# A change to a kernel

A Trainium2 kernel in Tile. Each change is traced through the code before it is run; then its result is given, and at the end why.

## The inputs

From the reference program:

~~~python
D_MODEL = 1024
BATCH = 1
SEQ = 1024
DEPTH = 2
N_MIXERS = 2
N_A_LAYERS = (DEPTH + 1) // 2
N_B_LAYERS = DEPTH // 2
DN_HEADS = 8
DN_HEAD_DIM = 128
DN_KEY = DN_HEADS * DN_HEAD_DIM
DN_VAL = DN_HEADS * DN_HEAD_DIM
DN_QKV = 2 * DN_KEY + DN_VAL
DN_IN = DN_QKV + DN_VAL + 2 * DN_HEADS
DN_CONV = 4
DN_CHUNK = 64
CF_CH = D_MODEL
CF_KERNEL = 31
FF_DIM = 4 * D_MODEL
ALPHA = (2.0 * DEPTH) ** 0.25
BETA_INIT = (8.0 * DEPTH) ** -0.25
N_MOD = 6
LN_EPS = 1e-5
RMS_EPS = 1e-6
L2_EPS = 1e-6
kernel_name = "hybrid_gdn_conformer_deepnorm_adaln"
_drawn_inputs = setup_inputs
def setup_inputs(seed: int = 0) -> dict:
    key = jax.random.key(seed)
    ks = jax.random.split(key, 24)
    nrm = jax.random.normal
    f32 = jnp.float32
    x = nrm(ks[0], (BATCH, SEQ, D_MODEL), f32)
    c = nrm(ks[1], (BATCH, D_MODEL), f32)
    ada_w = nrm(ks[2], (DEPTH, D_MODEL, N_MOD * D_MODEL), f32) * (0.1 * D_MODEL ** -0.5)
    ada_b = nrm(ks[3], (DEPTH, N_MOD * D_MODEL), f32) * 0.01
    ln_g = 1.0 + 0.01 * nrm(ks[4], (DEPTH, 2, D_MODEL), f32)
    ln_b = 0.01 * nrm(ks[5], (DEPTH, 2, D_MODEL), f32)
    dn_w_in = nrm(ks[6], (N_A_LAYERS, D_MODEL, DN_IN), f32) * D_MODEL ** -0.5
    dn_conv_w = nrm(ks[7], (N_A_LAYERS, DN_CONV, DN_QKV), f32) * DN_CONV ** -0.5
    dn_a_log = jnp.log(jax.random.uniform(ks[8], (N_A_LAYERS, DN_HEADS), f32, 1.0, 16.0))
    dt = jnp.exp(jax.random.uniform(ks[9], (N_A_LAYERS, DN_HEADS), f32, float(np.log(1e-3)), float(np.log(1e-1))))
    dn_dt_bias = dt + jnp.log(-jnp.expm1(-dt))
    dn_norm_w = 1.0 + 0.01 * nrm(ks[10], (N_A_LAYERS, DN_HEAD_DIM), f32)
    dn_w_out = nrm(ks[11], (N_A_LAYERS, DN_VAL, D_MODEL), f32) * (BETA_INIT * DN_VAL ** -0.5)
    cf_w_in = nrm(ks[12], (N_B_LAYERS, D_MODEL, 2 * CF_CH), f32) * D_MODEL ** -0.5
    cf_dw_w = nrm(ks[13], (N_B_LAYERS, CF_KERNEL, CF_CH), f32) * CF_KERNEL ** -0.5
    cf_dw_b = 0.01 * nrm(ks[14], (N_B_LAYERS, CF_CH), f32)
    cf_ln_g = 1.0 + 0.01 * nrm(ks[15], (N_B_LAYERS, CF_CH), f32)
    cf_ln_b = 0.01 * nrm(ks[16], (N_B_LAYERS, CF_CH), f32)
    cf_w_out = nrm(ks[17], (N_B_LAYERS, CF_CH, D_MODEL), f32) * (BETA_INIT * CF_CH ** -0.5)
    ff_w1 = nrm(ks[18], (DEPTH, D_MODEL, FF_DIM), f32) * D_MODEL ** -0.5
    ff_w2 = nrm(ks[19], (DEPTH, FF_DIM, D_MODEL), f32) * (BETA_INIT * FF_DIM ** -0.5)
    return {"x": x, "c": c, "ada_w": ada_w, "ada_b": ada_b, "ln_g": ln_g, "ln_b": ln_b,
            "dn_w_in": dn_w_in, "dn_conv_w": dn_conv_w, "dn_a_log": dn_a_log,
            "dn_dt_bias": dn_dt_bias, "dn_norm_w": dn_norm_w, "dn_w_out": dn_w_out,
            "cf_w_in": cf_w_in, "cf_dw_w": cf_dw_w, "cf_dw_b": cf_dw_b, "cf_ln_g": cf_ln_g,
            "cf_ln_b": cf_ln_b, "cf_w_out": cf_w_out, "ff_w1": ff_w1, "ff_w2": ff_w2}
def setup_inputs(seed=0):
    import zlib
    import numpy as np
    out = dict(_drawn_inputs(seed))
    spreads = {}
    factors = {'ada_b': 4.273,
     'ln_g': 2.77,
     'dn_norm_w': 36.327,
     'cf_dw_b': 8.0,
     'cf_ln_g': 64.0,
     'cf_ln_b': 64.0,
     'ln_b': 6.63}
    for name, (base, spread) in spreads.items():
        noise = np.random.default_rng([zlib.crc32(name.encode()), seed]).standard_normal(out[name].shape)
        drawn = base * np.exp(spread * noise) if base else spread * noise
        out[name] = __import__('jax').numpy.asarray(drawn.astype(out[name].dtype))
    for name, factor in factors.items():
        out[name] = (out[name] * factor).astype(out[name].dtype)
    return out
~~~

## The kernel

This version passes the check below. Parts that the changes do not touch are left out, as marked.

~~~python
from contextlib import ExitStack
import numpy as np
import concourse.bass as bass
import concourse.tile as tile
from concourse import mybir
from concourse._compat import with_exitstack
F32 = mybir.dt.float32
F32R = mybir.dt.float32r
AF = mybir.ActivationFunctionType
ALU = mybir.AluOpType
PSUM = bass.MemoryType.PSUM
DRAM = bass.MemoryType.DRAM
P = 128
D = 1024
S = 1024
KT = D // P
HALF = 512
NH = 8
NCH = S // P
NC2 = NCH // 2
CONV = 4
CFK = 31
FF = 4096
ALPHA = 4.0 ** 0.25
LN_EPS = 1e-5
RMS_EPS = 1e-6
L2_EPS = 1e-6
NB = 16
SKEW1 = 7
W_LEAD = (2.2, 0.95, 0.75)
ADA_AT = (-1.0, 0.6)
ADA_DENSE = 14
UP_AT = (0.02, 0.1, 0.2, 0.3)
RES_AT = (0.05,)
CF_AT = (0.02, 0.15, 0.25)
TAP = (0.23, 0.23)
TOK_AT = (0.0, 0.1, 0.15, 0.3)
ROWS_AT = (0.0, 0.1)
BACK_AT = (0.0, 0.12, 0.25, 0.35, 0.45, 0.6)
LN = {'ln00_0': (0.2, 0.6, 3.1, 4.3, 0.35), 'ln00_1': (0.3, 0.6, 3.1, 4.3, 0.35), 'ln01_0': (0.3, 0.6, 3.1, 4.3, 0.35), 'ln01_1': (0.3, 0.6, 3.1, 4.3, 0.35), 'lncf0': (0.1, 0.6, 3.1, 4.3, 0.35), 'lncf1': (0.1, 0.6, 3.1, 4.3, 0.35), 'ln10_0': (0.3, 0.6, 3.1, 4.3, 0.35), 'ln10_1': (0.3, 0.6, 3.1, 4.3, 0.35)}
EACH = ((7, 5, 5, 5, 5, 5, 5, 5), (0, 0, 0, 0, 8, 7, 7, 7))
COVER = (7, 14, 7)
LAST_AT = ((0.3, 0.4, 0.45, 0.6, 1.0, 1.1), (1.1, 1.2, 1.25, 1.4, 1.8, 1.9), (1.9, 2.0, 2.05, 2.2, 2.6, 2.7), (2.7, 2.8, 2.85, 3.0, 3.4, 3.5))
FIN_AT = ((0.1, 0.2, 0.25, 0.4, 0.7, 1.0), (0.25, 0.35, 0.4, 0.55, 0.85, 1.15), (-0.95, -0.85, 0.1, 0.2, 0.5, 0.6), (-0.85, -0.75, 0.2, 0.3, 0.6, 0.7))
W_HI = 0.02
W_LO = 0.37
CONV_AT = (0.02, 0.04, 0.207, 0.29, 0.33)
PREP_AT = (0.0, 0.03, 0.05, 0.12, 0.14, 0.17, 0.22, 0.25, 0.38, 0.41, 0.46, 0.49, 0.52)
DECAY_AT = (0.5, 0.95, 1.04)
SUB_AT = 0.15
INV_AT = (0.05, 0.12, 0.155, 0.2178, 0.2528, 0.3156, 0.3506, 0.4133, 0.4483, 0.5111, 0.5461, 0.6089, 0.6439, 0.7067, 0.7417, 0.8044, 0.8394, 0.9022, 0.9372)
SCAN_AT = (0.0, 0.035, 0.0833, 0.1183, 0.1667, 0.2017, 0.25, 0.285, 0.3333, 0.3683, 0.4167, 0.4517, 0.5, 0.535, 0.5833, 0.6183, 0.6667, 0.7017, 0.75, 0.785, 0.8333, 0.8683, 0.9167, 0.9517)
OUT_AT = (0.04, 0.2, 0.6, 0.63)
Z_AT = 0.03
DNO_AT = 0.03
OG_AT = 4.65
LATE_AT = (19.2, 19.8)
G0_AT = (-0.87, -0.86, -0.85, -0.83, -0.8, 0.85, 0.88, 0.9, 0.95)
FIRST_AT = ((-1.0, -0.96, -0.92, -0.88, -0.84), (-0.88, -0.84, -0.8, -0.76, -0.72), (-0.76, -0.72, -0.68, -0.64, -0.6), (-0.64, -0.6, -0.56, -0.52, -0.48), (-0.52, -0.48, -0.44, -0.4, -0.36), (-0.4, -0.36, -0.32, -0.28, -0.24), (-0.28, -0.24, -0.2, -0.16, -0.12))
W_FIRST = ((-0.8, -0.392, -0.252),)
H0_AT = (0.5, 1.5, 2.3, 2.8, 3.5, 4.5, 5.5, 6.2)
G1_AT = (0.02, 0.05, 0.1, 0.14, 0.2, 0.24, 0.64, 0.7, 0.75, 0.8)
PLAN = {0: (3, 0, ()), 1: (1, 2, ()), 2: (1, 2, ()), 3: (0, 3, ()), 4: (3, 1, ()), 16: (0, 2, ()), 17: (0, 2, (3,)), 18: (0, 0, (6, 0, 4, 7, 1))}
C_ADAB = 0
C_LNG = C_ADAB + 96
C_LNB = C_LNG + 32
C_CONV = C_LNB + 32
C_NORM = C_CONV + 96
C_DW = C_NORM + 1
C_DWB = C_DW + 8 * CFK
C_CG = C_DWB + 8
C_CB = C_CG + 8
NCOLS = C_CB + 8
K_ID = 0
K_TRI = 1
K_STR = 2
K_LOW = 3
NCONST = 4
CONSTW = NCONST * P + NB * NB + 8
_mark = lambda s: None
@with_exitstack
def tile_hybrid(ctx, tc, xT, c, adaT, cols, rows, gates, w_gate, w_first, w_dn, w_dno, w_cf, w_cfo,
                w_1, w_2, consts, out):
    nc = tc.nc
    ve, sc, te, gp = nc.vector, nc.scalar, nc.tensor, nc.gpsimd
    uid = [0]
    def nm(s):
        uid[0] += 1
        return f"{s}_{uid[0]}"
    class Bufs:
        def __init__(self, name, **tags):
            self.stack = ExitStack()
            self.pool, self.tags = self.stack.enter_context(tc.tile_pool(name=name, bufs=1)), tags
        def __call__(self, tag, n=HALF, dt=F32, p=P):
            return self.pool.tile([p, n] if isinstance(n, int) else [p] + n, dt, name=nm(tag), tag=tag,
                                  bufs=self.tags.get(tag, 1))
        def close(self):
            self.stack.close()
    cb = Bufs("const")
    hb = Bufs("act", tz=3, lo=20)
    wb = Bufs("weights", raw=3, whi=2, wlo=2)
    sm = Bufs("small", st=2, mv=2, lnst=2, lnrow=2, rs=2, nb=2, ssk=2, ssq=2, nk=2, br2=6, eq=6, gl=6, ss=3, Rt=2, vt=2)
    dr = ctx.enter_context(tc.tile_pool(name="dr", bufs=1, space=DRAM))
    pstack = ExitStack()
    banks = {}
    def psum_phase(**tags):
        pstack.close()
        banks["pool"] = pstack.enter_context(tc.tile_pool(name=nm("psum"), bufs=1, space=PSUM))
        banks.update(tags)
    def bank(tag):
        return banks["pool"].tile([P, HALF], F32, name=nm(tag), tag=tag, bufs=banks[tag])
    psum_phase(pd=2, pp=2, pi=2, ps=2)
    def blk(j):
        return slice(j * P, (j + 1) * P)
    def half_of(hf):
        return slice(hf * HALF, (hf + 1) * HALF)
    count = {}
    def did(*key):
        count[key] = count.get(key, 0) + 1
    def need(*key, n):
        assert count.get(key, 0) >= n, key
    mod = [[cb(f"mod{l}_{j}", KT) for j in range(6)] for l in range(2)]
    condb = cb("condb", D)
    def raw_tile(ap):
        raw = wb("raw", 1024)
        nc.sync.dma_start(raw, ap)
        return raw
    def ada(l, j, k):
        ada_sum(raw_tile(adaT[l, j * KT + k]), l, j, k)
    def ada_sum(raw, l, j, k):
        did("ada", l, j)
        ve.tensor_tensor_reduce(out=raw, in0=raw, in1=condb, op0=ALU.mult, op1=ALU.add,
                                scale=1.0, scalar=0.0, accum_out=mod[l][j][:, k:k + 1])
        a = C_ADAB + l * 48 + j * KT + k
        m = mod[l][j][:, k:k + 1]
        ve.scalar_tensor_tensor(m, m, 1.0 if j in (1, 2, 4, 5) else 0.0, col[:, a:a + 1], op0=ALU.add, op1=ALU.add)
    ada_left = [(l, j, k) for l, j in ((0, 2), (0, 3), (0, 4), (0, 5), (1, 0), (1, 1), (1, 2), (1, 3), (1, 4), (1, 5))
                for k in range(KT)]
    def ada_some(n):
        for _ in range(min(n, len(ada_left))):
            ada(*ada_left.pop(0))
    def load_w(ap):
        raw = raw_tile(ap)
        hi = wb("whi", 1024, F32R)
        sc.copy(hi, raw)
        lo = wb("wlo", 1024, F32R)
        ve.tensor_tensor(lo, raw, hi.bitcast(F32), op=ALU.subtract)
        return hi, lo
    def mm3(ps, w, off, acts, first=True, last=True):
        n = len(acts)
        for i, (ah, al) in enumerate(acts):
            s_ = slice(off + i * P, off + (i + 1) * P)
            te.matmul(ps, lhsT=w[0][:, s_], rhs=ah, start=(first and i == 0), stop=False)
            te.matmul(ps, lhsT=w[0][:, s_], rhs=al, start=False, stop=False)
            te.matmul(ps, lhsT=w[1][:, s_], rhs=ah, start=False, stop=(last and i == n - 1))
    H = [[None] * KT, [None] * KT]
    AX = [[None] * KT, [None] * KT]
    def ax_tile(k, hf):
        return hb(f"ax{k}_{hf}")
    def lo_of(lo, x32, hi):
        ve.tensor_tensor(lo, x32, hi.bitcast(F32), op=ALU.subtract)
    def put_h(k, hf, hi_op, x32):
        hi, lo = hb(f"hh{k}_{hf}", dt=F32R), hb("lo", dt=F32R)
        hi_op(hi)
        lo_of(lo, x32, hi)
        H[hf][k] = (hi, lo)
    def power(o, i, e):
        gp.tensor_tensor(o, i, expo[e][:, 0:i.shape[1]], op=ALU.pow)
    def resid(ps, k, hf, g):
        ve.scalar_tensor_tensor(AX[hf][k], ps, g[:, k:k + 1], AX[hf][k], op0=ALU.mult, op1=ALU.add)
    def x_again(k, hf):
        AX[hf][k] = ax_tile(k, hf)
        nc.sync.dma_start(AX[hf][k], xT[k][:, half_of(hf)])
        gp.tensor_scalar(AX[hf][k], AX[hf][k], ALPHA, None, op0=ALU.mult)
    def out_tile(w_dram, g, k, hf, per=0):
        w = load_w(w_dram[k])
        ada_some(per)
        ps = bank("pd")
        for j in range(KT):
            mm3(ps, w, j * P, [H[hf][j]], j == 0, j == KT - 1)
            if j < KT - 1:
                yield
        resid(ps, k, hf, g)
        yield
    def run(g):
        for _ in g:
            pass
    def out_proj(w_dram, g, hf, per=0):
        for k in range(KT):
            run(out_tile(w_dram, g, k, hf, per))
    _mark('ada0')
    nc.sync.dma_start(condb, c.broadcast_to([P, D]))
    sc.activation(condb, condb, AF.Silu)
    col = cb("col", NCOLS)
    nc.sync.dma_start(col, cols)
    def h0(k, hf):
        t = hb("tz")
        nc.sync.dma_start(t, xT[k][:, half_of(hf)])
        s_, b_ = mod[0][1][:, k:k + 1], mod[0][0][:, k:k + 1]
        x32 = hb("tz")
        sc.activation(x32, t, AF.Identity, bias=b_, scale=s_)
        put_h(k, hf, lambda hi: sc.activation(hi, t, AF.Identity, bias=b_, scale=s_), x32)
    first = [bank(t) for t in ("pd", "pd", "pp", "pp", "pi", "pi", "ps", "ps")]
    for k in range(KT):
        ada(0, 0, k)
        ada(0, 1, k)
        h0(k, 0)
        w = load_w(w_first[k])
        for n, ps in enumerate(first):
            mm3(ps, w, n * P, [H[0][k]], k == 0, k == KT - 1)
    kcl = cb("kcl", CONSTW)
    nc.sync.dma_start(kcl, consts)
    kc = kcl[:, 0:NCONST * P].rearrange("p (n m) -> p n m", m=P)
    low16 = kc[:, K_LOW, :]
    eye = kcl[:, NCONST * P:NCONST * P + NB * NB]
    blk_mask = kcl[:, NCONST * P + NB * NB:]
    gate_c = cb("gate_c", [2, NH])
    nc.sync.dma_start(gate_c, gates.rearrange("(o a) h -> o a h", o=1).broadcast_to([P, 2, NH]))
    ident = kc[:, K_ID, :]
    ones = cb("ones", 1)
    gp.memset(ones, 1.0)
    expo = {}
    for e in (0.5, -0.5):
        expo[e] = cb(nm("expo"), NC2)
        gp.memset(expo[e], e)
    dp = Bufs("dnp")
    db = Bufs("dn", pre=2, k=4, q=4, v=2, NT=2, A=2, Xc=2, o=2, gb=2)
    VC = [P, NC2, P]
    GS = [P, NH, NC2]
    future = dp("future", P)
    ve.tensor_scalar(future, kc[:, K_TRI, :], -1.0, 1.0e30, op0=ALU.add, op1=ALU.mult)
    nea = dp("nea", NH)
    sc.activation(nea, gate_c[:, 0, :], AF.Exp)
    ve.tensor_scalar(nea, nea, -1.0, None, op0=ALU.mult)
    hist = dp("hist", [24, CONV - 1])
    gp.memset(hist, 0.0)
    states = [dp(f"S{h}", P) for h in range(NH)]
    beta, gam, negam, kdec, gdr = {}, {}, {}, {}, {}
    def v3(t):
        return t.rearrange("p (c m) -> p c m", m=P)
    def bc_col(t2d):
        return t2d.unsqueeze(2).broadcast_to(VC)
    def flat(t):
        return t.rearrange("p h c -> p (h c)")
    def token_gates(hf):
        if hf == 0:
            ps = first[0]
        else:
            ps = yield
        gt = hb("tz")
        sc.copy(gt[0:16, :], ps[0:16, :])
        yield
        gps = bank("pp")
        for j in range(NC2):
            te.transpose(gps[:, j * 16:(j + 1) * 16], gt[0:16, blk(j)], ident[0:16, 0:16])
        yield
        gv = gps[:, 0:64].rearrange("p (c t h) -> p t h c", t=2, h=NH)
        def tile_(name):
            return dp(f"{name}{hf}", [NH, NC2])
        b_, gx, gy, gz, gq, gcol = [tile_(n) for n in ("beta", "gx", "gy", "gz", "gq", "gcol")]
        sc.activation(b_, gv[:, 0], AF.Sigmoid)
# ... lines 262 to 265 left out
        yield
        gp.tensor_scalar(gz, gy, 2.0, None, op0=ALU.add)
        yield
        ve.reciprocal(gz, gz)
# ... lines 270 to 272 left out
        for t_ in range(15, 0, -2):
            gp.tensor_mul(gq, gq, gz)
            gp.tensor_scalar(gq, gq, 2.0 / t_, None, op0=ALU.add)
        gp.tensor_mul(gq, gq, gy)
        gp.tensor_scalar(gx, gx, 0.0, None, op0=ALU.max)
        gp.tensor_add(gq, gq, gx)
        gp.tensor_tensor(gcol, gq, nea.unsqueeze(2).broadcast_to(GS), op=ALU.mult)
        yield
        n = NH * NC2
        ps = bank("pp")
        te.matmul(ps[:, 0:n], lhsT=kc[:, K_TRI, :], rhs=flat(gcol), start=True, stop=True)
        te.matmul(ps[:, n:2 * n], lhsT=kc[:, K_STR, :], rhs=flat(gcol), start=True, stop=True)
        yield
        gm, ng, kd = [tile_(x) for x in ("gam", "negam", "kdec")]
        ve.tensor_copy(flat(gm), ps[:, 0:n])
        sc.activation(flat(kd), ps[:, n:2 * n], AF.Exp)
        sc.activation(ng, gm, AF.Exp)
        yield
        ve.tensor_scalar(ng, ng, -1.0, None, op0=ALU.mult)
        ps = bank("pp")
        te.transpose(ps[0:n, 0:P], flat(gm), ident)
        yield
        grow = dp("grow", P, p=n)
        ve.tensor_copy(grow, ps[0:n, 0:P])
        d = dr.tile([NH, HALF], F32, name=nm("gdr"))
        nc.sync.dma_start(d.rearrange("h (c p) -> (h c) p", p=P), grow)
        beta[hf], gam[hf], negam[hf], kdec[hf], gdr[hf] = b_, gm, ng, kd, d
        yield
    def split_w(ap, d):
        raw = raw_tile(ap)
        yield
        hi = wb("whi", 1024, F32R)
        sc.copy(hi, raw)
        yield
        lo = wb("wlo", 1024, F32R)
        ve.tensor_tensor(lo, raw, hi.bitcast(F32), op=ALU.subtract)
        d["w"] = (hi, lo)
        yield
    def dense_mm(d, hf, v):
        ps = bank("pd")
        for j in range(KT):
            assert count.get(("h", hf, j), 0) == v
            mm3(ps, d["w"], j * P, [H[hf][j]], j == 0, j == KT - 1)
            if j == KT - 1:
                d["ps"] = ps
            yield
    def conv(d, nt, hf, tag, out):
        ps = d["ps"]
        pre = db("pre", HALF + CONV - 1)
        gp.tensor_copy(pre[:, 0:CONV - 1], hist[:, nt, :])
        sc.copy(pre[:, CONV - 1:], ps)
        if hf == 0:
            gp.tensor_copy(hist[:, nt, :], pre[:, HALF:])
        a = db(tag)
        b_ = C_CONV + nt * CONV
        sc.activation(a, ps, AF.Copy, scale=col[:, b_ + 3:b_ + 4])
        yield
        for j in range(3):
            ve.scalar_tensor_tensor(a, pre[:, j:j + HALF], col[:, b_ + j:b_ + j + 1], a,
                                    op0=ALU.mult, op1=ALU.add)
            yield
# ... lines 334 to 336 left out
    def z_out(d, h, hf):
        AX[hf][h] = ax_tile(h, hf)
        sc.activation(AX[hf][h], d["ps"], AF.Silu)
        yield
    def dno_out(d, k, hf):
        need("ada", 0, 2, n=KT)
        resid(d["ps"], k, hf, mod[0][2])
        yield
    def temp(kind, u):
        i = {"V": u % 2, "kd": 2 + u % 3, "E": 5 + u % 3}[kind]
        return hb(f"ax{i}_{1 if u < 10 else 0}")
    def head_decay(u, d):
        hf, h = divmod(u, NH)
        gb = db("gb")
        nc.sync.dma_start(gb, gdr[hf][h:h + 1, :].broadcast_to([P, HALF]))
        yield
        E = temp("E", u)
# ... lines 354 to 359 left out
        gl = d["gl"] = sm("gl", NC2)
# ... lines 361 to 363 left out
    def head_prep(u, d):
        hf, h = divmod(u, NH)
        k = d["k"]
        kd = temp("kd", u)
        ssk, ssq = sm("ssk", NC2), sm("ssq", NC2)
# ... lines 369 to 374 left out
        gp.tensor_scalar(ssk, ssk, L2_EPS, None, op0=ALU.add)
# ... lines 376 to 380 left out
        nk = sm("nk", NC2)
        power(nk, ssk, 0.5)
        br2 = d["br2"] = sm("br2", NC2)
# ... lines 384 to 386 left out
        NT = d["NT"] = db("NT")
# ... lines 388 to 391 left out
        d_in = dr.tile([NC2, pitch], F32, name=nm("d_in"), tag="d_in", bufs=2)
        nc.sync.dma_start(bass.AP(d_in.tensor, d_in.offset, [[P, P], [pitch, NC2], [1, P]]), v3(NT))
        A = d["A"] = db("A", [NB, NB], p=32)
# ... lines 395 to 406 left out
        gp.tensor_scalar(ssq, ssq, L2_EPS, None, op0=ALU.add)
# ... lines 408 to 413 left out
        ve.tensor_tensor(v3(vn), v3(ps), bc_col(nk), op=ALU.mult)
        d["vn"] = vn
        eq = d["eq"] = sm("eq", NC2)
# ... lines 417 to 428 left out
    def head_sub(u, d):
        A, X, T = d["A"], db("X", [NB, NB], p=32), db("T", [NB, NB], p=32)
# ... lines 431 to 437 left out
        d_out = dr.tile([32, NB * NB], F32, name=nm("d_out"), tag="d_out", bufs=2)
        nc.sync.dma_start(d_out, X.rearrange("p a b -> p (a b)"))
        Xc = d["Xc"] = db("Xc", [NC2, NB])
        nc.sync.dma_start(Xc, bass.AP(d_out.tensor, d_out.offset, [[NB, P], [8 * NB * NB, NC2], [1, NB]]))
        yield
    def head_inv(u, d):
        NT = d["NT"]
        V, VT, W = temp("V", u), db("VT"), db("W")
        sh = [P, NC2, 8, NB]
        ve.tensor_tensor(V.rearrange("p (c j b) -> p c j b", c=NC2, j=8), d["Xc"].unsqueeze(2).broadcast_to(sh),
                         blk_mask.unsqueeze(1).unsqueeze(3).broadcast_to(sh), op=ALU.mult)
        yield
        def transposed(n):
            ps = bank("pi")
            for j in range(NC2):
                te.transpose(ps[0:n, j * n:(j + 1) * n], V[0:n, j * P:j * P + n], ident[0:n, 0:n])
            yield
            sc.copy(VT[0:n].rearrange("p (c m) -> p c m", c=NC2)[:, :, 0:n],
                    ps[0:n, 0:NC2 * n].rearrange("p (c m) -> p c m", c=NC2))
            yield
        def at(t, j, r, c, n):
            return t[r:r + n, j * P + c:j * P + c + n]
        yield from transposed(P)
# ... lines 461 to 472 left out
        for b_, n in ((32, P), (64, 64)):
            yield from transposed(n)
            w = bank("pi")
            for j in range(NC2):
                for r in range(0, P, 2 * b_):
                    te.matmul(at(w, j, r + b_, r, b_), lhsT=at(NT, j, r, r + b_, b_), rhs=at(VT, j, r, r, b_),
                              start=True, stop=True)
            yield
# ... lines 481 to 484 left out
            for j in range(NC2):
                for r in range(0, P, 2 * b_):
                    te.matmul(at(x, j, r, r + b_, b_), lhsT=at(W, j, r + b_, r, b_), rhs=at(V, j, r + b_, r + b_, b_),
                              start=True, stop=True)
            yield
# ... lines 490 to 495 left out
    def head_scan(u, d):
        hf, h = divmod(u, NH)
        k, vn = d["k"], d["vn"]
        o_tok = db("o")
        ss = sm("ss", NC2)
        need("scan", h, n=hf)
        St = states[h]
        for j in range(NC2):
            ch = hf * NC2 + j
            cs = blk(j)
            if ch == 0:
                Rt = vn[:, cs]
                yield
            else:
                pp = bank("ps")
                te.matmul(pp[:, 0:P], lhsT=k[:, cs], rhs=St, start=True, stop=True)
                yield
                Rt = sm("Rt", P)
                ve.scalar_tensor_tensor(Rt, pp[:, 0:P], negam[hf][:, h, j:j + 1], vn[:, cs], op0=ALU.mult, op1=ALU.add)
            yield
            pu = bank("ps")
            te.matmul(pu[:, 0:P], lhsT=d["V"][:, cs], rhs=Rt, start=True, stop=True)
            yield
            vt = sm("vt", P)
            ve.tensor_scalar(vt, pu[:, 0:P], d["br2"][:, j:j + 1], None, op0=ALU.mult)
            yield
            if ch < NCH - 1:
                pS = bank("ps")
                te.matmul(pS[:, 0:P], lhsT=d["kd"][:, cs], rhs=vt, start=True, stop=True)
            po = bank("ps")
            if ch:
                te.matmul(po[:, 0:P], lhsT=d["qs"][:, cs], rhs=St, start=True, stop=False)
            te.matmul(po[:, 0:P], lhsT=d["kq"][:, cs], rhs=vt, start=(ch == 0), stop=True)
            yield
            if ch < NCH - 1:
                if ch == 0:
                    ve.tensor_copy(St, pS[:, 0:P])
                else:
                    ve.scalar_tensor_tensor(St, St, d["gl"][:, j:j + 1], pS[:, 0:P], op0=ALU.mult, op1=ALU.add)
            sc.copy(o_tok[:, cs], po[:, 0:P])
            sc.activation(po[:, 0:P], po[:, 0:P], AF.Square, accum_out=ss[:, j:j + 1])
            if j == NC2 - 1:
                d["o"], d["ss"] = o_tok, ss
                did("scan", h)
            yield
    def head_out(u, d):
        hf, h = divmod(u, NH)
        o, ss = d["o"], d["ss"]
        ve.scalar_tensor_tensor(ss, ss, 1.0 / P, d["eq"], op0=ALU.mult, op1=ALU.add)
        power(ss, ss, -0.5)
        yield
        ve.tensor_tensor(v3(o), v3(o), bc_col(ss), op=ALU.mult)
        yield
        ps = bank("ps")
        for j in range(NC2):
            te.transpose(ps[:, blk(j)], o[:, blk(j)], ident)
        yield
        ve.scalar_tensor_tensor(AX[hf][h], ps, col[:, C_NORM:C_NORM + 1], AX[hf][h], op0=ALU.mult, op1=ALU.mult)
        did("out", hf, h)
        yield
    def once(f, *a):
        f(*a)
        yield
    events = []
    def add(lab, g, *times):
        for t_ in times:
            events.append((t_, len(events), lab, g))
    def spaced(a, b, n):
        return [a + (b - a) * i / n for i in range(n)]
    last = list(W_FIRST)
    def tile_events(lab, ap, hf, t0, dur, post, *post_at):
        d = {}
        add(lab, split_w(ap, d), *last.pop(0))
        if not last:
            last.append((t0 - dur, t0 + W_HI * dur, t0 + W_LO * dur))
        add(lab, dense_mm(d, hf, 2 if lab == "dno0" else 1), *[t0 + (i + 0.5) * dur / KT for i in range(KT)])
        add(lab, post(d), *[t0 + dur + p_ for p_ in post_at])
    def proj_events(u, tag, t0, dur):
        hf, h = divmod(u, NH)
        nt = {"q": 0, "k": 8, "v": 16}[tag] + h
        tile_events(f"proj{hf}{h}", w_dn[nt], hf, t0, dur, lambda d: conv(d, nt, hf, tag, heads[u]), *CONV_AT)
    def z_events(i, t0, dur):
        hf, h = divmod(i, NH)
        add(f"z{hf}", once(ada_some, 1), t0)
        tile_events(f"z{hf}", w_dn[24 + h], hf, t0, dur, lambda d: z_out(d, h, hf), Z_AT)
    def gate_events(t0, dur):
        g = token_gates(1)
        d = {}
        def post(d):
            g.send(None)
            g.send(d["ps"])
            yield
            yield from g
        tile_events("gates1", w_gate, 1, t0, dur, post, *G1_AT)
    def x_new(k):
        need("h", 0, k, n=2)
        x_again(k, 0)
    def dno_events(k, t0, dur):
        x_at, r_at = (LATE_AT[0], LATE_AT[1] - t0 - dur) if k in (1, 2, 5) else (t0 - 0.3, DNO_AT)
        add("dno0", once(x_new, k), x_at)
        add("dno0", once(ada_some, 1), t0)
        tile_events("dno0", w_dno[k], 0, t0, dur, lambda d: dno_out(d, k, 0), r_at)
# ... lines 598 to 606 left out
    for t_ in range(19):
        np_, nz, ks = plan[t_]
        dur = 1.0 / (np_ + nz + len(ks) + (t_ == 7))
        at = t_
        if t_ == 7:
            gate_events(at, dur)
            at += dur
        for _ in range(nz):
            z_events(zs, at, dur)
            zs, at = zs + 1, at + dur
        for _ in range(np_):
            proj_events(*order[done], at, dur)
            done, at = done + 1, at + dur
        for k in ks:
            dno_events(k, at, dur)
            at += dur
    for u in range(2 * NH):
        n = f"{u // 8}{u % 8}"
        add("prep" + n, head_decay(u, heads[u]), *[max(u + p_, 0.98 + p_ / 100) for p_ in DECAY_AT])
        add("prep" + n, head_prep(u, heads[u]), *[u + 1 + p_ for p_ in PREP_AT])
        add("inv" + n, head_sub(u, heads[u]), u + 1 + SUB_AT)
        add("inv" + n, head_inv(u, heads[u]), *[u + 2 + p_ for p_ in INV_AT])
        add("scan" + n, head_scan(u, heads[u]), *[u + 3 + p_ for p_ in SCAN_AT])
        add("scan" + n, head_out(u, heads[u]), *[u + 4 + p_ for p_ in OUT_AT])
    def h1(k):
        h0(k, 1)
        did("h", 1, k)
    for k in range(KT):
        count["h", 0, k] = 1
        add("h0B", once(h1, k), H0_AT[k])
    def og(k, hf):
        need("out", hf, k, n=1)
        did("h", hf, k)
        put_h(k, hf, lambda hi: sc.copy(hi, AX[hf][k]), AX[hf][k])
    for k in range(KT):
        add("og", once(og, k, 0), max(k + OG_AT, 8.1 + k * 0.1))
        add("og", once(og, k, 1), max(k + 8 + OG_AT, 18.1 + k * 0.1))
    add("gates0", token_gates(0), -1, *G0_AT)
    with tc.manual_schedule(engines={mybir.EngineType.PE, mybir.EngineType.DVE, mybir.EngineType.Activation}):
        for _, _, lab, g in sorted(events, key=lambda e: e[:2]):
            _mark(lab)
            next(g, None)
    db.close()
    dp.close()
    psum_phase(pd=3, pp=5)
    lb = Bufs("ln", tl=4)
    mb = Bufs("mlp", xh=4, xl=4, ts=2, cv=8, u=4)
    chist = cb("chist", [KT, CFK - 1])
    gp.memset(chist, 0.0)
    CV = [[None] * KT, [None] * KT]
    events.clear()
    goal = {}
    def ver(hf):
        return goal.get(("ln", hf), 0)
    def dense(lab, w_dram, t0, dur, mm, n, *posts):
        d = {}
        add(lab, split_w(w_dram, d), *[t0 - o * dur for o in W_LEAD])
        add(lab, mm(d), *[t0 + (i + 0.5) * dur / n for i in range(n)])
        if ada_todo and (t0 < ADA_DENSE or t0 % 2 == 0):
            add("ada", ada_steps(*ada_todo.pop(0)), t0 + ADA_AT[0], t0 + ADA_AT[1])
        for g, at, offs in posts:
            add(lab, g(d), *[t0 + at * dur + o for o in offs])
    ada_todo, ada_left[:] = list(ada_left), []
    def ada_steps(l, j, k):
        raw = raw_tile(adaT[l, j * KT + k])
        yield
        ada_sum(raw, l, j, k)
        yield
    def wide_mm(hf, v):
        def mm(d):
            ps = bank("pd")
            for j in range(KT):
                need("h", hf, n=(v - 1) * KT + j + 1)
                mm3(ps, d["w"], j * P, [H[hf][j]], j == 0, j == KT - 1)
                if j == KT - 1:
                    d[0] = ps
                if j % 2:
                    yield
        return mm
    def res_post(ps, k, hf, l, j, v):
        goal["ax", hf] = goal.get(("ax", hf), 0) + 1
        def post(d):
            need("axn", hf, n=(v - 1) * KT + k + 1)
            need("ada", l, j, n=KT)
            resid(d[ps], k, hf, mod[l][j])
            did("ax", hf)
            yield
        return post
    def out_job(lab, w_dram, k, hf, l, t0, v):
        dense(lab, w_dram[k], t0, 1.0, wide_mm(hf, v), 4, (res_post(0, k, hf, l, 2, v), 1.0, RES_AT))
    def up_job(l, ci, f, hf, hid, t0):
        v = ver(hf)
        def post(d):
            r = hb("tz")
            sc.activation(r, d[0], AF.Relu)
            yield
            hi, lo = mb("xh", dt=F32R), mb("xl", dt=F32R)
            sc.activation(hi, r, AF.Square)
            yield
            s_ = mb("ts")
            sc.activation(s_, r, AF.Square)
            yield
            lo_of(lo, s_, hi)
            hid.append((hi, lo))
            yield
        dense(f"m{l}_up{hf}", w_1[l, ci * 4 + f], t0, 1.0, wide_mm(hf, v), 4, (post, 1.0, UP_AT))
    def hid_mm(hid, late, c0=0, c1=HALF):
        def mm(d):
            ps = [bank("pd"), bank("pd")]
            steps = [(0, 0, 3), (1, 0, 3), (0, 3, 4), (1, 3, 4)] if late else [(0, 0, 2), (0, 2, 4), (1, 0, 2), (1, 2, 4)]
            for j, a, b in steps:
                assert len(hid) >= b
                mm3(ps[j][:, 0:c1 - c0], d["w"], j * 512 + a * P, [(h[:, c0:c1], l[:, c0:c1]) for h, l in hid[a:b]],
                    a == 0, b == 4)
                if b == 4:
                    d[j] = ps[j]
                yield
        return mm
    def dn_job(l, ci, q, hf, hid, t0):
        dense(f"m{l}_dn{hf}", w_2[l, ci, q], t0, 1.0, hid_mm(hid, q == 0), 4,
              *[(res_post(j, q * 2 + j, hf, l, 5, ver(hf)), (0.5, 0.75)[q == 0] if j == 0 else 1.0, RES_AT) for j in range(2)])
    def cf_job(hf, ct, t0):
        d = {}
        v = ver(hf)
        for i in range(2):
            def keep(e, i=i):
                d[i] = e[0]
                yield
            dense(f"cfin{hf}", w_cf[i * KT + ct], t0 + i, 1.0, wide_mm(hf, v), 4, (keep, 1.0, (0.0,)))
        def post():
            sg = hb("tz")
            sc.activation(sg, d[1], AF.Sigmoid)
            yield
            u = mb("u", HALF + CFK - 1)
            gp.tensor_copy(u[:, 0:CFK - 1], chist[:, ct, :])
            need("cf", ct, n=hf)
            ve.tensor_tensor(u[:, CFK - 1:], d[0], sg, op=ALU.mult)
            if hf == 0:
                gp.tensor_copy(chist[:, ct, :], u[:, HALF:])
            did("cf", ct)
            yield
            cv = mb("cv")
            b_ = C_DW + ct * CFK
            sc.activation(cv, u[:, CFK - 1:], AF.Identity, bias=col[:, C_DWB + ct:C_DWB + ct + 1],
                          scale=col[:, b_ + CFK - 1:b_ + CFK])
            yield
            for j in range(CFK - 1):
                ve.scalar_tensor_tensor(cv, u[:, j:j + HALF], col[:, b_ + j:b_ + j + 1], cv,
                                        op0=ALU.mult, op1=ALU.add)
                if j == CFK - 2:
                    CV[hf][ct] = cv
                    did("cv", hf)
                yield
        at = max(t0 + 2 + CF_AT[2], conv_end[0])
        conv_end[0] = at + TAP[hf] * (CFK - 1)
        add(f"conv{hf}", post(), t0 + 2 + CF_AT[0], t0 + 2 + CF_AT[1], at, *spaced(at + 0.1, conv_end[0] + 0.1, CFK - 1))
    conv_end = [0.0]
    def ln_stats(r, tt, d, rs, nb):
        st = sm("st", [2, 6])
        pss = d["ps"] = []
        for g in range(2):
            ps = bank("pp")
            for j in range(4):
                te.transpose(ps[:, blk(j)], r[g * 4 + j][:, blk(tt)], ident)
            pss.append(ps)
            yield
            if g == 0:
                ve.bn_stats(st[:, 0, :], ps)
                yield
        ve.bn_stats(st[:, 1, :], pss[1])
        mv = sm("mv", 2)
        ve.bn_aggr(mv, st)
        gp.tensor_scalar(rs, mv[:, 1:2], LN_EPS, None, op0=ALU.add)
        power(rs, rs, -0.5)
        gp.tensor_scalar(nb, mv[:, 0:1], rs, -1.0, op0=ALU.mult, op1=ALU.mult)
        d.update(mv=mv, rs=rs, nb=nb)
        yield
    def ln_job(lab, hf, src, evac, t0):
        n_ax = goal.get(("ax", hf), 0)
        key = ("cv" if src is CV else "ax", hf)
        n = KT if src is CV else n_ax
        s, ds = {}, [{} for _ in range(4)]
        def tok(tt):
            need(*key, n=n if lab == "ln00_0" else n - 4)
            if not s:
                s["st"] = sm("lnst", [2, 4])
            stats = ln_stats(src[hf], tt, ds[tt], s["st"][:, 0, tt:tt + 1], s["st"][:, 1, tt:tt + 1])
            for i, _ in enumerate(stats):
                yield
                if i == 1:
                    need(*key, n=n)
        def rows_():
            assert all("rs" in d for d in ds)
            s["r"] = list(src[hf])
            ps = bank("pp")
            te.transpose(ps[0:8, 0:P], s["st"].rearrange("p a t -> p (a t)"), ident)
            yield
            t = sm("lnrow", P, p=8)
            sc.copy(t, ps[0:8, 0:P])
            d = dr.tile([8, P], F32, name=nm("lnd"), tag="lnd", bufs=2)
            nc.sync.dma_start(d, t)
            s["b"] = [hb("lo"), hb("lo")]
            for a in range(2):
                nc.sync.dma_start(s["b"][a], bass.AP(d.tensor, d.offset + a * HALF, [[0, P], [1, HALF]]))
            yield
        def back(k):
            t = lb("tl")
            ve.tensor_tensor(t, s["r"][k], s["b"][0], op=ALU.mult)
            yield
            ve.tensor_tensor(t, t, s["b"][1], op=ALU.add)
            yield
            yield from evac(k, t)
        at, tok_p, rows_t, back_t, back_p = LN[lab]
# ... lines 820 to 839 left out
    lnc = {}
    def ln_mod(lab, hf, l, which, t0):
        def evac(k, t):
            sg, sb, ag, ab = [lnc[l, which][:, i, k:k + 1] for i in range(4)]
            hi, lo = hb(f"hh{k}_{hf}", dt=F32R), hb("lo", dt=F32R)
            sc.activation(hi, t, AF.Identity, bias=sb, scale=sg)
            yield
            AX[hf][k] = ax_tile(k, hf)
            sc.activation(AX[hf][k], t, AF.Identity, bias=ab, scale=ag)
            did("axn", hf)
            yield
            sc.activation(t, t, AF.Identity, bias=sb, scale=sg)
            yield
            lo_of(lo, t, hi)
            H[hf][k] = (hi, lo)
            did("h", hf)
            yield
        if (l, which) not in seen:
            seen.add((l, which))
            add(lab, once(mod_cols, l, which), t0 + LN[lab][3] - 3.0)
        ln_job(lab, hf, AX, evac, t0)
    seen = set()
    def ln_silu(lab, hf, t0):
        def evac(k, t):
            sc.activation(t, t, AF.Silu, bias=col[:, C_CB + k:C_CB + k + 1], scale=col[:, C_CG + k:C_CG + k + 1])
            yield
            hi, lo = hb(f"hh{k}_{hf}", dt=F32R), hb("lo", dt=F32R)
            sc.copy(hi, t)
            yield
            yield
            lo_of(lo, t, hi)
            H[hf][k] = (hi, lo)
            did("h", hf)
            did("axn", hf)
            yield
        ln_job(lab, hf, CV, evac, t0)
    now = [0.0]
    def tick(n=1):
        now[0] += n
        return now[0] - n
    def pieces(l, ci, hf):
        hid = []
        return [lambda t, f=f: up_job(l, ci, f, hf, hid, t) for f in range(4)] + \
               [lambda t, q=q: dn_job(l, ci, q, hf, hid, t) for q in range(KT // 2)]
    rest = [k for k in (1, 2, 5) if k not in PLAN[18][2]]
    for k in rest:
# ... lines 886 to 888 left out
    count["h", 0] = count["h", 1] = count["axn", 0] = count["axn", 1] = KT
    goal["ln", 0] = goal["ln", 1] = 1
    for k in rest:
        out_job("dno0", w_dno, k, 0, 0, tick(), 1)
    ln_mod("ln00_0", 0, 0, 0, now[0])
    for k in range(KT):
        out_job("dno1", w_dno, k, 1, 0, tick(), 1)
    fill = [p_ for ci in range(1, 8) for p_ in pieces(0, ci, 1)]
    todo = pieces(0, 0, 0)
    ln_mod("ln00_1", 1, 0, 0, now[0])
    todo += pieces(0, 0, 1) + [p_ for ci in range(1, 8) for p_ in pieces(0, ci, 0)]
    for p_ in todo:
        p_(tick())
    def take(n):
        for _ in range(n):
            fill.pop(0)(tick())
    def window(hf, t_next):
        for ct in range(KT):
            take(EACH[hf][ct])
            cf_job(hf, ct, tick(2))
        take(len(fill) - COVER[hf])
        ln_silu(f"lncf{hf}", hf, max(now[0], conv_end[0]))
    ln_mod("ln01_0", 0, 0, 1, now[0])
    window(0, 0)
    take(len(fill))
    ln_mod("ln01_1", 1, 0, 1, now[0])
    for k in range(KT):
        out_job("cfo0", w_cfo, k, 0, 1, tick(), ver(0))
    ln_mod("ln10_0", 0, 1, 0, now[0])
    fill = [p_ for ci in range(SKEW1) for p_ in pieces(1, ci, 0)]
    window(1, 0)
    take(COVER[2])
    for k in range(KT):
        out_job("cfo1", w_cfo, k, 1, 1, tick(), ver(1))
    ln_mod("ln10_1", 1, 1, 0, now[0])
    take(len(fill))
    for p_ in [p_ for ci in range(7) for p_ in pieces(1, ci, 1)] + [p_ for ci in range(SKEW1, 8) for p_ in pieces(1, ci, 0)]:
        p_(tick())
    rw = []
    def load_rows():
        for i in range(2):
            for g in range(2):
                t = mb("cv")
                nc.sync.dma_start(t, rows[i:i + 1, half_of(g)].broadcast_to([P, HALF]))
                rw.append(t)
    def ln_last(hf, tt, n):
        need("ax", hf, n=n - 4)
        d = {}
        for i, _ in enumerate(ln_stats(AX[hf], tt, d, sm("rs", 1), sm("nb", 1))):
            yield
            if i == 1:
                need("ax", hf, n=n)
        t0 = (hf * 4 + tt) * P
        xn = [hb("lo"), hb("lo")]
        for g in range(2):
            if g and tt % 2 == 0:
                sc.activation(xn[g], d["ps"][g], AF.Identity, bias=d["nb"], scale=d["rs"])
                gp.tensor_tensor(xn[g], xn[g], rw[g], op=ALU.mult)
                gp.tensor_tensor(xn[g], xn[g], rw[2 + g], op=ALU.add)
            else:
                ve.scalar_tensor_tensor(xn[g], d["ps"][g], d["mv"][:, 0:1], rw[g], op0=ALU.subtract, op1=ALU.mult)
                ve.scalar_tensor_tensor(xn[g], xn[g], d["rs"], rw[2 + g], op0=ALU.mult, op1=ALU.add)
            nc.sync.dma_start(out[t0:t0 + P, half_of(g)], xn[g])
            yield
    def last_job(q, dp_, hid, t0):
        qs = slice(q * 256, (q + 1) * 256)
        def post(j):
            def f(d):
                k = dp_ * 2 + j
                ve.scalar_tensor_tensor(AX[1][k][:, qs], d[j][:, 0:256], mod[1][5][:, k:k + 1], AX[1][k][:, qs],
                                        op0=ALU.mult, op1=ALU.add)
                did("ax", 1)
                yield
            return f
        late = q == 0 and dp_ == 0
        dense("m1_last", w_2[1, 7, dp_], t0, 0.5, hid_mm(hid, late, q * 256, q * 256 + 256), 4,
              (post(0), 0.75 if late else 0.5, RES_AT), (post(1), 1.0, RES_AT))
    add("rows", once(load_rows), now[0] - 8)
    hid = []
    for tt in range(4):
        add("fin0", ln_last(0, tt, goal["ax", 0]), *[now[0] + o for o in LAST_AT[tt]])
    for f in range(4):
        up_job(1, 7, f, 1, hid, tick())
    n = goal["ax", 1]
    for q in range(2):
# ... lines 974 to 978 left out
        for _, _, lab, g in sorted(events, key=lambda e: e[:2]):
# ... lines 980 to 986 left out
def _wtiles(w):
    k, n = w.shape
    return np.ascontiguousarray(w.reshape(k // P, P, n // P, P).transpose(2, 1, 0, 3)).reshape(n // P, P, k)
def _cols(v):
    return v.reshape(-1, P).T
def _consts():
    i = np.arange(P)
    r, c_ = i[:, None], i[None, :]
    m = [r == c_, r <= c_, r > c_, ((r // NB) % 2 == 1) & (c_ // NB == r // NB - 1),
         np.broadcast_to(np.eye(NB).reshape(1, -1), (P, NB * NB)), r // NB == np.arange(8)[None, :]]
    return np.concatenate([a.astype(np.float32) for a in m], axis=1)
# ... lines 998 to 1025 left out
def kernel(**inputs):
# ... lines 1027 to 1031 left out
    for name, a in layout(**{k: np.asarray(v) for k, v in inputs.items()}).items():
        a = np.ascontiguousarray(a)
        arrays[f"in_{name}_dram"] = a
        args.append(nc.dram_tensor(f"in_{name}_dram", a.shape, mybir.dt.from_np(a.dtype), kind="ExternalInput").ap())
    args.append(nc.dram_tensor("out_0_dram", (S, D), F32, kind="ExternalOutput").ap())
# ... lines 1037 to 1041 left out
~~~

## The check

Each version is built for the chip and then run in the instruction-level simulator with its race detector on. The run must end, and the outputs must be finite and agree with the reference within bounds. A version can fail by a data race, a semaphore race, a deadlock, NaN or inf, wrong values, a read of memory that it has not written, or a refusal by the build. The simulator fills memory that was never written with NaN and refuses most reads of bytes that still belong to an earlier tile. Tile gives a tile its slot at its first write; tiles of one tag take their slots in the order in which the code first writes them, while other ready work may be reordered; a deadlock over slots is found when the kernel is built.

## Change 1, to the kernel above

~~~diff
--- before.py
+++ after.py
@@ -27,7 +27,10 @@
 L2_EPS = 1e-6
 NB = 16
 SKEW1 = 7
-W_LEAD = (2.2, 0.95, 0.75)
+TL = 4
+TS = 1
+UB = 4
+W_LEAD = (3.0, 1.3, 1.1)
 ADA_AT = (-1.0, 0.6)
 ADA_DENSE = 14
 UP_AT = (0.02, 0.1, 0.2, 0.3)
@@ -71,12 +74,11 @@
 C_CG = C_DWB + 8
 C_CB = C_CG + 8
 NCOLS = C_CB + 8
-K_ID = 0
-K_TRI = 1
-K_STR = 2
-K_LOW = 3
-NCONST = 4
-CONSTW = NCONST * P + NB * NB + 8
+K_TRI = 0
+K_STR = 1
+K_LOW = 2
+NCONST = 3
+CONSTW = P + NCONST * P + NB * NB + 8
 _mark = lambda s: None
 @with_exitstack
 def tile_hybrid(ctx, tc, xT, c, adaT, cols, rows, gates, w_gate, w_first, w_dn, w_dno, w_cf, w_cfo,
@@ -99,7 +101,7 @@
     cb = Bufs("const")
     hb = Bufs("act", tz=3, lo=20)
     wb = Bufs("weights", raw=3, whi=2, wlo=2)
-    sm = Bufs("small", st=2, mv=2, lnst=2, lnrow=2, rs=2, nb=2, ssk=2, ssq=2, nk=2, br2=6, eq=6, gl=6, ss=3, Rt=2, vt=2)
+    sm = Bufs("small", st=2, mv=2, lnst=2, lnrow=2, rs=2, nb=2, ssk=2, ssq=2, nk=2, br2=6, eq=6, gl=6, ss=3)
     dr = ctx.enter_context(tc.tile_pool(name="dr", bufs=1, space=DRAM))
     pstack = ExitStack()
     banks = {}
@@ -125,8 +127,12 @@
         raw = wb("raw", 1024)
         nc.sync.dma_start(raw, ap)
         return raw
-    def ada(l, j, k):
-        ada_sum(raw_tile(adaT[l, j * KT + k]), l, j, k)
+    def ada(l, j, k, raw=None):
+        if raw is None:
+            raw = raw_tile(adaT[l, j * KT + k])
+        else:
+            nc.sync.dma_start(raw, adaT[l, j * KT + k])
+        ada_sum(raw, l, j, k)
     def ada_sum(raw, l, j, k):
         did("ada", l, j)
         ve.tensor_tensor_reduce(out=raw, in0=raw, in1=condb, op0=ALU.mult, op1=ALU.add,
@@ -193,38 +199,42 @@
     sc.activation(condb, condb, AF.Silu)
     col = cb("col", NCOLS)
     nc.sync.dma_start(col, cols)
-    def h0(k, hf):
-        t = hb("tz")
+    def h0(k, hf, b=None):
+        b = b or hb
+        t = b("tz")
         nc.sync.dma_start(t, xT[k][:, half_of(hf)])
         s_, b_ = mod[0][1][:, k:k + 1], mod[0][0][:, k:k + 1]
-        x32 = hb("tz")
+        x32 = b("tz")
         sc.activation(x32, t, AF.Identity, bias=b_, scale=s_)
         put_h(k, hf, lambda hi: sc.activation(hi, t, AF.Identity, bias=b_, scale=s_), x32)
+    sb = Bufs("start", raw=6, tz=6)
     first = [bank(t) for t in ("pd", "pd", "pp", "pp", "pi", "pi", "ps", "ps")]
     for k in range(KT):
-        ada(0, 0, k)
-        ada(0, 1, k)
-        h0(k, 0)
+        ada(0, 0, k, sb("raw", D))
+        ada(0, 1, k, sb("raw", D))
+        h0(k, 0, sb)
         w = load_w(w_first[k])
         for n, ps in enumerate(first):
             mm3(ps, w, n * P, [H[0][k]], k == 0, k == KT - 1)
-    kcl = cb("kcl", CONSTW)
-    nc.sync.dma_start(kcl, consts)
+    sb.close()
+    ident = cb("ident", P)
+    nc.sync.dma_start(ident, consts[:, 0:P])
+    dp = Bufs("dnp")
+    kcl = dp("kcl", CONSTW - P)
+    nc.sync.dma_start(kcl, consts[:, P:])
     kc = kcl[:, 0:NCONST * P].rearrange("p (n m) -> p n m", m=P)
     low16 = kc[:, K_LOW, :]
     eye = kcl[:, NCONST * P:NCONST * P + NB * NB]
     blk_mask = kcl[:, NCONST * P + NB * NB:]
     gate_c = cb("gate_c", [2, NH])
     nc.sync.dma_start(gate_c, gates.rearrange("(o a) h -> o a h", o=1).broadcast_to([P, 2, NH]))
-    ident = kc[:, K_ID, :]
     ones = cb("ones", 1)
     gp.memset(ones, 1.0)
     expo = {}
     for e in (0.5, -0.5):
         expo[e] = cb(nm("expo"), NC2)
         gp.memset(expo[e], e)
-    dp = Bufs("dnp")
-    db = Bufs("dn", pre=2, k=4, q=4, v=2, NT=2, A=2, Xc=2, o=2, gb=2)
+    db = Bufs("dn", pre=2, k=4, q=4, v=2, NT=2, A=2, Xc=2, o=2, gb=2, Rt=2, vt=2)
     VC = [P, NC2, P]
     GS = [P, NH, NC2]
     future = dp("future", P)
@@ -298,13 +308,13 @@
         nc.sync.dma_start(d.rearrange("h (c p) -> (h c) p", p=P), grow)
         beta[hf], gam[hf], negam[hf], kdec[hf], gdr[hf] = b_, gm, ng, kd, d
         yield
-    def split_w(ap, d):
+    def split_w(ap, d, b=wb):
         raw = raw_tile(ap)
         yield
-        hi = wb("whi", 1024, F32R)
+        hi = b("whi", 1024, F32R)
         sc.copy(hi, raw)
         yield
-        lo = wb("wlo", 1024, F32R)
+        lo = b("wlo", 1024, F32R)
         ve.tensor_tensor(lo, raw, hi.bitcast(F32), op=ALU.subtract)
         d["w"] = (hi, lo)
         yield
@@ -510,13 +520,13 @@
                 pp = bank("ps")
                 te.matmul(pp[:, 0:P], lhsT=k[:, cs], rhs=St, start=True, stop=True)
                 yield
-                Rt = sm("Rt", P)
+                Rt = db("Rt", P)
                 ve.scalar_tensor_tensor(Rt, pp[:, 0:P], negam[hf][:, h, j:j + 1], vn[:, cs], op0=ALU.mult, op1=ALU.add)
             yield
             pu = bank("ps")
             te.matmul(pu[:, 0:P], lhsT=d["V"][:, cs], rhs=Rt, start=True, stop=True)
             yield
-            vt = sm("vt", P)
+            vt = db("vt", P)
             ve.tensor_scalar(vt, pu[:, 0:P], d["br2"][:, j:j + 1], None, op0=ALU.mult)
             yield
             if ch < NCH - 1:
@@ -649,18 +659,20 @@
     db.close()
     dp.close()
     psum_phase(pd=3, pp=5)
-    lb = Bufs("ln", tl=4)
-    mb = Bufs("mlp", xh=4, xl=4, ts=2, cv=8, u=4)
+    lb = Bufs("ln", tl=TL)
+    mb = Bufs("mlp", xh=4, xl=4, ts=TS, cv=8, u=UB)
     chist = cb("chist", [KT, CFK - 1])
     gp.memset(chist, 0.0)
     CV = [[None] * KT, [None] * KT]
     events.clear()
     goal = {}
+    turn = [0]
     def ver(hf):
         return goal.get(("ln", hf), 0)
     def dense(lab, w_dram, t0, dur, mm, n, *posts):
         d = {}
-        add(lab, split_w(w_dram, d), *[t0 - o * dur for o in W_LEAD])
+        turn[0] = (turn[0] + 1) % 3
+        add(lab, split_w(w_dram, d, lb if turn[0] == 0 else wb), *[t0 - o * dur for o in W_LEAD])
         add(lab, mm(d), *[t0 + (i + 0.5) * dur / n for i in range(n)])
         if ada_todo and (t0 < ADA_DENSE or t0 % 2 == 0):
             add("ada", ada_steps(*ada_todo.pop(0)), t0 + ADA_AT[0], t0 + ADA_AT[1])
@@ -713,7 +725,9 @@
     def hid_mm(hid, late, c0=0, c1=HALF):
         def mm(d):
             ps = [bank("pd"), bank("pd")]
-            steps = [(0, 0, 3), (1, 0, 3), (0, 3, 4), (1, 3, 4)] if late else [(0, 0, 2), (0, 2, 4), (1, 0, 2), (1, 2, 4)]
+            steps = [(0, 0, 2), (0, 2, 4), (1, 0, 2), (1, 2, 4)]
+            if late:
+                steps = [(0, 0, 3), (1, 0, 3), (0, 3, 4), (1, 3, 4)]
             for j, a, b in steps:
                 assert len(hid) >= b
                 mm3(ps[j][:, 0:c1 - c0], d["w"], j * 512 + a * P, [(h[:, c0:c1], l[:, c0:c1]) for h, l in hid[a:b]],
@@ -723,8 +737,9 @@
                 yield
         return mm
     def dn_job(l, ci, q, hf, hid, t0):
+        ends = (0.75 if q == 0 else 0.5, 1.0)
         dense(f"m{l}_dn{hf}", w_2[l, ci, q], t0, 1.0, hid_mm(hid, q == 0), 4,
-              *[(res_post(j, q * 2 + j, hf, l, 5, ver(hf)), (0.5, 0.75)[q == 0] if j == 0 else 1.0, RES_AT) for j in range(2)])
+              *[(res_post(j, q * 2 + j, hf, l, 5, ver(hf)), ends[j], RES_AT) for j in range(2)])
     def cf_job(hf, ct, t0):
         d = {}
         v = ver(hf)
@@ -759,7 +774,8 @@
                 yield
         at = max(t0 + 2 + CF_AT[2], conv_end[0])
         conv_end[0] = at + TAP[hf] * (CFK - 1)
-        add(f"conv{hf}", post(), t0 + 2 + CF_AT[0], t0 + 2 + CF_AT[1], at, *spaced(at + 0.1, conv_end[0] + 0.1, CFK - 1))
+        add(f"conv{hf}", post(), t0 + 2 + CF_AT[0], t0 + 2 + CF_AT[1], at,
+            *spaced(at + 0.1, conv_end[0] + 0.1, CFK - 1))
     conv_end = [0.0]
     def ln_stats(r, tt, d, rs, nb):
         st = sm("st", [2, 6])
@@ -915,15 +931,16 @@
     for k in range(KT):
         out_job("cfo0", w_cfo, k, 0, 1, tick(), ver(0))
     ln_mod("ln10_0", 0, 1, 0, now[0])
-    fill = [p_ for ci in range(SKEW1) for p_ in pieces(1, ci, 0)]
+    fill = [p_ for ci in range(8) for p_ in pieces(1, ci, 0)]
     window(1, 0)
     take(COVER[2])
     for k in range(KT):
         out_job("cfo1", w_cfo, k, 1, 1, tick(), ver(1))
     ln_mod("ln10_1", 1, 1, 0, now[0])
     take(len(fill))
-    for p_ in [p_ for ci in range(7) for p_ in pieces(1, ci, 1)] + [p_ for ci in range(SKEW1, 8) for p_ in pieces(1, ci, 0)]:
-        p_(tick())
+    for ci in range(7):
+        for p_ in pieces(1, ci, 1):
+            p_(tick())
     rw = []
     def load_rows():
         for i in range(2):
~~~

### Trace

1. The diff, hunk by hunk.
 - Constants: `TL=4`, `TS=1`, `UB=4`; `W_LEAD` becomes (3.0, 1.3, 1.1).
 - Constant columns: `K_ID` goes, the other indices drop by one, and `CONSTW` is regrouped.
 - `sm` loses tags `Rt`, `vt`; `db` gains them with 2 bufs each.
 - `ada` accepts a ready raw tile; `h0` accepts a pool. New pool `start` (raw 6, tz 6) serves the first loop and is closed after it.
 - `ident` is its own tile in `cb`; `kcl` moves to `dp`, loaded from `consts[:, P:]`.
 - `split_w` takes a pool; `dense` sends every third job to `lb`, with new tags `whi`, `wlo` there (1 buf each).
 - `ts` 2 to 1. `hid_mm`, `dn_job` and the conv `add` are reworded.
 - `fill` takes all 8 chunks of half 0 in layer 1; the trailing list keeps only 7 chunks of half 1.

2. Constants. `_consts` concatenates r==c (128 columns), r<=c, r>c, the low mask, the 256-column eye and the 8-column block mask: 776. `CONSTW` is 128+384+264 = 776. `ident` reads columns 0:128, the identity. `kcl` has 648 columns starting at source column 128, so index 0 is r<=c (`K_TRI`), 1 is r>c, 2 is the low mask. `eye` starts at 384 and `blk_mask` at 640, ending at 648. All match.

3. Does anything read `kcl` after `dp.close()`? The printed LN phase transposes with `ident`, now in `cb`; `kc`, `eye` and `blk_mask` are named only in the delta part. `future` reads `kc[:, K_TRI, :]` after the DMA. The omitted parts cannot be checked for `K_ID`; no printed line still names it.

4. Start pool. `ada(0, 0, k, sb("raw", D))` creates a tile, the DMA in the else branch writes it, then the reduce reads it. Two raws per k over 6 slots: k=0 takes 0,1; k=3 reuses 0,1 after k=0's reduces. `h0` takes two `tz` per k; k=3 reuses k=0's. Nothing from `sb` is kept: `put_h` stores tiles of `hb`, and its `hi` and `lo` read t and x32 before close. The later `h1` calls `h0(k, 1)`, where `b or hb` gives `hb`. `Bufs` has no length method, so the instance is true. After close, `dp` and `db` may reuse the bytes, and Tile tracks those accesses. The inner `sb` in `evac` is a local name.

5. `Rt`, `vt`. `db("Rt", P)` gives the same shape with 2 slots. `db` is open throughout the scan and closes after the event loop. The calls keep their order, so slot reuse is the same as under `sm`.

6. Weight slots. Turn runs 1,2,0,1,2,0: turns 1,2 use the two `wb` slots, turn 0 the single `lb` slot. Jobs 0,1 take wb slots 0,1; job 2 takes lb; job 3 takes wb slot 0 (job 0); job 4 slot 1 (job 1); job 5 lb (job 2). Every job n thus takes job n-3's slot. Its hi is issued at n-1.3, and job n-3's last matmul at n-3+0.875 = n-2.125. The writer is traced after the last reader, so no circular wait. With dur 0.5 at T: hi at T-0.65 and job n-3 ended near T-2.1. The next, at T+0.5, writes hi at T-0.15, and its n-3 is the job at T-2, ended at T-1.125. Fine.

7. Raw slots (3), shared with ada. Jobs 0,1,2 load at -3,-2,-1; ada of job 0 loads at -1, before R2 by event number. R2 needs R0, whose subtract is at -1.1. At 0, A1 needs R1, read at -0.1; R3 needs A0, whose reduce comes at +0.6. Can that wait close a cycle? The R3 load on Sync waits for a DVE instruction at 0.6. R3's first consumer is the ACT copy at 1.7. A0's own DMA was issued earlier, so the reduce at 0.6 depends on nothing behind R3. A middle trip T is the same: R(T+3) waits for the reduce at T+0.6, consumer at T+1.7.

8. Could another Sync DMA stuck behind that load be needed before T+0.6? The row broadcast of `rows_` is issued at +3.2 and read from +4.3, a gap of 1.1 against a block of at most 0.6. The `rows` load is at now-8, after `ada_todo` is presumably drained; its readers are far later. No cycle.

9. `ts` with one slot. Written at job end +0.2 or later, read by `lo_of` at +0.3; the next `up_job` writes one tick later. The reader is always traced first. Closed by `UP_AT`.

10. Space in the LN phase, in bytes, small tiles rounded to 32. `act`: (3+20+16+16)·2048 = 112640. `weights`: 7·4096 = 28672. `ln`: 8192+8192 = 16384. `mlp`: 17·2048 + 4·2176 = 43520. `const`: condb 4096, col 2144, ident 512, mod 384, chist 960, gate_c 64, ones 32, expo 64, about 384 for `lnc` (`mod_cols` is left out) = 8640. `small`: lnrow 1024 plus about 1248 = 2272. Sum 212128. The Trainium skill gives 224 minus 16 KiB, that is about 208 KiB (about 212,800 bytes). Room of about 700 bytes, subject to the hidden tiles. The old total was about 210624, so growth is near 1.5 KB.

11. Space elsewhere. Start phase: 112640+28672+36864 plus under 15 KB is comfortable. The delta phase only moves 2592 and 2048 bytes between live pools.

12. Reordered MLP. `fill` has 64 pieces. Window takes 29, then 35-14 = 21, leaving 14; `take(7)` and the final 7 empty it. Convolutions: start W, last end 2.25+8·6.9 = W+57.45; `ln_silu` now starts at W+66 instead of W+58. Its cover before `cfo1` is still 7, and `ln10_1` still has 7.

13. Are chunks lost or repeated? Half 0: ci 0..7, once each. Half 1: 0..6, then the four `up_job(1, 7, ...)` and `last_job`. Version and `goal` counts are taken at the call. `hh*_0` and the half-0 `lo` tiles are released earlier, which lowers pressure on the 20 `lo` slots. At the new junction, chunk 6 of half 1 ends its matmuls at T-0.125 and chunk 7's first `xh` is written at T+1.1. `fin0` needs ax of half 0, complete long before.

14. `hid_mm` and `dn_job` select the same values: late steps for q==0, ends 0.75 or 0.5.

15. Weighing. No certain fault was found. The riskiest new access is the turn-0 hi/lo in the single `lb` slot, closed by job n-3's last matmul at n-2.125 before the write at n-1.3. The remaining risk is the narrow space total with hidden tiles, then the raw wait. The forecast is that the version passes.

Verdict before the run: it passes the check (chance of passing: 82 in 100).

### Result

The version passed the check.

## Why change 1 passed

A near version deadlocked:

~~~text
DeadlockException: Deadlock detected!
Tile u_2984_14933 (needed by I-14934, InstTensorCopy from kernel.py::756) is waiting for a slot of tag 'u' of pool 'mlp' (bufs=3); all of that tag's slots are held by u_2914_14602, u_2932_14701, u_2963_14828.
Tile raw_2995_14998 (needed by I-14999, InstDMACopy from kernel.py::129) is waiting for a slot of tag 'raw' of pool 'weights' (bufs=3); all of that tag's slots are held by raw_2973_14867, raw_2980_14912, raw_2986_14953.
If the tiles on a line above must be live at the same time, raise bufs= for their tag or give some of them another tag.
  line 1054, in kernel: with _tile.TileContext(nc) as tc:
~~~

From that version to this one (the hunks that bear on the fault; 7 others are left out):

~~~diff
--- before.py
+++ after.py
@@ -28,8 +28,8 @@
 NB = 16
 SKEW1 = 7
-TL = 3
+TL = 4
 TS = 1
-UB = 3
-W_LEAD = (2.2, 0.95, 0.75)
+UB = 4
+W_LEAD = (3.0, 1.3, 1.1)
 ADA_AT = (-1.0, 0.6)
 ADA_DENSE = 14
~~~

The tightest place is the supply of `u` slots in the second convolution window. Its first four `EACH[1]` entries are 0, so `cf_job` starts at W, W+2, W+4 and W+6. The tiles `u` are first written at W+2.15, 4.15, 6.15 and 8.15. `TAP[1]` times 30 is 6.9 ticks, so the first convolution's taps run from about W+2.35 to W+9.02. The fourth `u` is therefore needed while the first is still being read.

`UB = 4`, used in `u=UB`, gives it a slot of its own. The fifth is written at W+18.15, long after W+9.02, and the later ones have wider gaps.

The near version had `UB = 3`. Its message shows `u_2984_14933`, needed by I-14934, waiting while three tiles hold every slot. I-14934 is likely the `chist` copy into the fourth `u` of this window. In the event order, which the DVE follows if the left-out lines before the second event loop keep it by hand as the first loop does, the multiply into that `u` stands before the first tile's remaining taps, so the slot can never come free. The `raw` line is likely a consequence, since the weight subtracts that free `raw` slots queue on the same DVE (the `ada` jobs are used up before this window). The deciding rule comes from the code's order and the message: a tag needs as many slots as tiles that must be live at the same time, as the `u` tiles must here under the DVE order kept by hand.

`TL` and `W_LEAD` also differ, and no run separates them.

On a chip. No chip run of this version is shown, and a pass in the simulator leaves that open.

The trace in hindsight. The forecast was right. The `u` count that the near run exposes was never made: step 1 lists `UB=4`, and step 12 computes the 57.45 end of the convolutions but not how many `u` tiles are live. Steps 6 to 9 did the useful work on weight, raw and `ts` slots. Recounted, 2.125 against 1.3, the 0.6 reduce against the 1.7 copy, and the total of 212128 bytes with about 700 spare all hold. The result settles the doubts about hidden tiles in that total and about the raw wait. Steps 3 and 10 leaned on left-out lines, and step 7 left the `ada` supply to step 8's guess "presumably drained".

To carry over. When pool depths or schedule times are named and retuned together, count for each tag the tiles live at once in the densest window, and check whether a new tile's first write stands before the oldest tile's last read in a hand-ordered engine's stream.
